# A change to a kernel

A Trainium2 kernel in raw Bass. Each change is traced through the code before it is run; then its result is given, and at the end why.

## The inputs

From the reference program:

~~~python
D_MODEL = 1024
BATCH = 1
SEQ = 128
DEPTH = 4
DEC_BATCH = 1
DEC_SEQ = 128
PAST_LEN = 128
GRID_W = 64
N_MIXERS = 4
N_LAYERS_FOURIER = (DEPTH + 3) // 4
N_LAYERS_NA = (DEPTH + 2) // 4
N_LAYERS_GMLP = (DEPTH + 1) // 4
N_LAYERS_SSD = DEPTH // 4
N_MOD = 6
EPS = 1e-6
NEG_INF = -1e30
FNET_GROUPS = 8
FNET_GROUP_DIM = D_MODEL // FNET_GROUPS
NA_HEADS = 16
NA_HEAD_DIM = D_MODEL // NA_HEADS
NA_WIN_ROWS_MAX = 8
NA_WIN_COLS = 16
NA_COL_BLOCK = 16
NA_COL_BAND = NA_COL_BLOCK + NA_WIN_COLS
CTX_Q_BLOCK = 128
GMLP_CHUNK = 128
GMLP_DFF = 2 * D_MODEL
GMLP_GROUPS = 8
GMLP_GROUP_DIM = GMLP_DFF // GMLP_GROUPS
SSD_D_INNER = 2 * D_MODEL
SSD_HEAD_DIM = 64
SSD_HEADS = SSD_D_INNER // SSD_HEAD_DIM
SSD_GROUPS = 8
SSD_STATE = 128
SSD_CONV = 4
SSD_CHUNK = 128
SSD_CONV_DIM = SSD_D_INNER + 2 * SSD_GROUPS * SSD_STATE
SSD_PROJ = SSD_D_INNER + SSD_CONV_DIM + 2 * SSD_HEADS
MOE_GROUPS = 4
MOE_EXPERTS_PER_GROUP = 4
MOE_EXPERTS = MOE_GROUPS * MOE_EXPERTS_PER_GROUP
~~~

The reference program's inputs, by name, type and shape:

~~~text
x_prompt: float32 [1, 128, 1024]
x_sample: float32 [1, 128, 1024]
cache_k: float32 [1, 1, 16, 128, 64]
cache_v: float32 [1, 1, 16, 128, 64]
state_ssm_fwd: float32 [1, 1, 32, 64, 128]
state_ssm_bwd: float32 [1, 1, 32, 64, 128]
c: float32 [1, 1024]
c_ctx: float32 [1024]
ada_w: float32 [4, 1024, 6144]
ada_b: float32 [4, 6144]
norm1_g: float32 [4, 1024]
norm2_g: float32 [4, 1024]
final_g: float32 [1024]
fnet_w_o: float32 [1, 1024, 1024]
na_w_qkv: float32 [1, 1024, 3072]
na_w_o: float32 [1, 1024, 1024]
na_rpb: float32 [1, 16, 15, 31]
gmlp_w_in: float32 [1, 1024, 4096]
gmlp_g_v: float32 [1, 2048]
gmlp_w_s: float32 [1, 8, 128, 128]
gmlp_b_s: float32 [1, 8, 128]
gmlp_w_out: float32 [1, 2048, 1024]
ssd_w_in: float32 [1, 1024, 6208]
ssd_conv_w: float32 [1, 4, 4096]
ssd_conv_b: float32 [1, 4096]
ssd_a_log: float32 [1, 2, 32]
ssd_dt_bias: float32 [1, 2, 32]
ssd_d_skip: float32 [1, 32]
ssd_g_norm: float32 [1, 2048]
ssd_w_out: float32 [1, 2048, 1024]
moe_w_gr: float32 [4, 1024, 4]
moe_b_gr: float32 [4, 4]
moe_w_er: float32 [4, 1024, 16]
moe_b_er: float32 [4, 16]
moe_w_gate: float32 [4, 16, 1024, 512]
moe_w_up: float32 [4, 16, 1024, 512]
moe_w_down: float32 [4, 16, 512, 1024]
~~~

## The kernel

This version passes the check below. Parts that the changes do not touch are left out, as marked.

~~~python
import numpy as np
import concourse.bass as bass
from concourse import mybir
from contextlib import ExitStack
FP32 = mybir.dt.float32
ALU = mybir.AluOpType
ACT = mybir.ActivationFunctionType
AX = mybir.AxisListType
P = 128
D = 1024
DC = D // P
S = 2
T = S * P
DEPTH = 4
EPS = 1e-6
RING = 4
SLOT_COLS = 512
# ... lines 18 to 20 left out
E = 16
EG = 4
FF = 512
NR = EG + E
GDFF = 2048
SG = 8
HPG = 4
SH = 32
XBC = 4096
# ... lines 30 to 35 stand in the diff
QUARTERS = 4
def ada_names(l, rounds=range(ROUNDS)):
    return [f"A{l}.{r}.{q}" for r in rounds for q in range(QUARTERS)]
# ... lines 39 to 44 left out
    head, after = late_ada(n)
# ... lines 46 to 61 left out
LOADS = [(n, w) for n in range(DEPTH) for w in MIX[n] + MOE]
AT = {nw: k for k, nw in enumerate(LOADS)}
# ... lines 64 to 77 left out
    room, before, use = [None] * len(LOADS), [None] * len(LOADS), [0] * len(LOADS)
    last, uses, entered = {}, [0] * (RING + 3), set()
# ... lines 80 to 98 left out
        last[b] = k
# ... lines 100 to 106 left out
VEC_AT, _n = {}, 0
for _name, _w in VECS:
# ... lines 109 to 115 stand in the diff
    with ctx:
        def sb(name, shape):
            return ctx.enter_context(nc.sbuf_tensor(name, shape, FP32))
        def sem(name):
            return ctx.enter_context(nc.semaphore(name))
        ring = sb("ring", [P, RING, DC * SLOT_COLS])
        hid = sb("hid", [P, S, D])
        xn = sb("xn", [P, S, D])
        at = sb("at", [P, DC, T])
# ... lines 125 to 128 left out
        condp = sb("condT", [P, DC, 32])
        biasT = sb("biasT", [P, 2, P])
        adarow = sb("adarow", [P, SLOT_COLS])
# ... lines 132 to 138 stand in the diff
        outtmp = sb("outtmp", [P, 2, SLOT_COLS])
        rt = sb("rt", [P, 24, S, EG])
        rlog = sb("rlog", [P, S, NR])
        rsel = sb("rsel", [P, S, EG, EG])
        posr = sb("posr", [P, S + 1, E])
        sel16 = sb("sel16", [P, S, E])
# ... lines 145 to 166 left out
        squares = [carve(10240, 1, D), carve(5376, 1, D)]
# ... lines 168 to 172 left out
        ft = carve(1024, DC, T)
# ... lines 174 to 179 left out
        oT = at
# ... lines 181 to 185 left out
        uT = carve(0, 16, T)
# ... lines 187 to 210 left out
        psum = ctx.enter_context(nc.psum_tensor("psum", [P, 8, 512], FP32))
        ps = [psum[:, i, :] for i in range(8)]
        def bank(i, *shape):
            v = ps[i][:, :int(np.prod(shape))]
            if len(shape) == 2:
                v = v.rearrange("p (a b) -> p a b", a=shape[0])
            elif len(shape) == 3:
                v = v.rearrange("p (a b c) -> p a b c", a=shape[0], b=shape[1])
            return v
# ... lines 220 to 222 left out
        def mat(name):
            return mats[:, MAT_AT[name], :]
# ... lines 225 to 233 left out
        slot_done = sem("slot_done")
        vecs_in, mats_in, consts_in = sem("vecs_in"), sem("mats_in"), sem("consts_in")
# ... lines 236 to 241 left out
        turn_mm, mod_ready = sem("turn_mm"), sem("mod_ready")
        finalg_in = sem("finalg_in")
        gsc_ready = sem("gsc_ready")
        gate_saved, gate_in = sem("gate_saved"), sem("gate_in")
# ... lines 246 to 252 stand in the diff
        sel_ready, pos_mm, ov_known = sem("sel_ready"), sem("pos_mm"), sem("ov_known")
        onehot_ready, gt_mm, gt_ev = sem("onehot_ready"), sem("gt_mm"), sem("gt_ev")
# ... lines 255 to 268 left out
        sp_mm, sp_ev = sem("spatial_mm"), sem("gated_ready")
# ... lines 270 to 281 left out
        h0_in = [sem("h0_in_even"), sem("h0_in_odd")]
# ... lines 283 to 289 stand in the diff
            return w[rows0:rows0 + D, cols].rearrange("(c p) n -> p c n", p=P)
# ... lines 291 to 293 left out
        def _(sp):
            def room_free(k):
                n = LOADS[k][0]
                if BEFORE[k] is not None:
                    sp.wait_ge(slot_done, BEFORE[k] + 1)
# ... lines 299 to 311 left out
            def dense_of(n, w):
# ... lines 313 to 320 left out
                src, j = {"Q": (a["na_w_qkv"], j), "I": (a["gmlp_w_in"], j), "X": (a["ssd_w_in"], 4 + j), "Z": (a["ssd_w_in"], j)}[kind]
                return block_of(src[0], 0, slice(j * SLOT_COLS, (j + 1) * SLOT_COLS))
            sp.dma_start(vecs[:, :], a["vecs"]).then_inc(vecs_in, 16)
            for k in ISSUE:
# ... lines 325 to 350 left out
                if w == f"D{LAST}.1":
                    sp.wait_ge(ov_known, n + 1)
                    flag = sp.value_load(ovi[0:1, 0:1], min_val=0, max_val=1)
                    with sp.If(flag > 0):
                        sp.wait_ge(v_go, 1 * n + 1)
                        with sp.Fori(0, E) as e:
                            for q, wn in enumerate(("moe_w_gate", "moe_w_up", "moe_w_down")):
# ... lines 358 to 362 left out
                                for h in range(2):
                                    c = 4 if q < 2 else 2
                                    dst = spill_w[h].rearrange("p (c n) -> p c n", c=c)
                                    src = rows[:, :, c * h:c * h + c, :].rearrange("o p c n -> p (o c) n")
# ... lines 367 to 370 left out
        def _(pool):
            pool.memset(condp[:, :, :], 0.0).then_inc(condp_zero, 1)
            def gate_spread(n, which):
                pool.wait_ge(ada_ev, 3 * n + which + 2)
                for h in range(2):
                    at0 = 64 * which + 32 * h
                    pool.dma_start(gate_rows[n, which][:, h * 512:(h + 1) * 512], gaterow[at0:at0 + S, :]).then_inc(gate_saved, 16)
                pool.wait_ge(gate_saved, 32 * (2 * n + which + 1))
                pool.dma_start(gate[:, which, :, :], gate_rows[n, which].partition_broadcast(P)).then_inc(gate_in, 16)
            for j in range(EG):
# ... lines 381 to 387 stand in the diff
                if n == 0:
                    gate_spread(0, 0)
                    gate_spread(0, 1)
                if l in small_in:
                    if n:
                        pool.wait_ge(h_ready, 8 * n)
# ... lines 394 to 479 left out
        def _(pe):
            def arrive(k):
                pe.wait_ge(full[ROOM[k]], (32 if ROOM[k] == RING + 2 else 16) * (USE[k] + 1))
# ... lines 483 to 487 left out
            def dense_tok(k, s, dst, src=at, c0=0, nk=DC, start=True, stop=True, cols=SLOT_COLS, wc0=0):
                for c in range(nk):
                    last = nc.tensor.matmul(dst, src[:, c0 + c, s * P:(s + 1) * P], slot(k)[:, wc0 + c, 0:cols],
                                            start=(start and c == 0), stop=(stop and c == nk - 1))
                return last
            def y_turned(u):
# ... lines 494 to 497 left out
                for c in range(2):
# ... lines 499 to 519 stand in the diff
                last = dense_tok(k, s, ps[out_bank(n, j, s)][:, :], xbcT, 4 * q, 4, q == 0, q == 3, wc0=4 * (q % 2))
                if s == 0 and q == 3:
                    last.then_inc(o_mm, 1)
                if s and q % 2:
                    last.then_inc(slot_done, 1)
            def ada_slot(n, w):
                l, r, q = (int(x) for x in w[1:].split("."))
                k = AT[n, w]
                arrive(k)
                if q == 0 and 3 * l + r:
                    pe.wait_ge(ada_ev, 3 * l + r)
                for c in range(2):
                    for g in range(4):
                        last = nc.tensor.matmul(ps[7][32 * g:32 * g + 32, :], condp[:, 2 * q + c, :],
                                                slot_rows(k)[:, c, g * SLOT_COLS:(g + 1) * SLOT_COLS],
                                                start=(q == 0 and c == 0), stop=False)
                last.then_inc(slot_done, 1)
                if q == QUARTERS - 1:
                    for m in range(4):
                        for g in range(4):
                            hh, i = divmod(l * NMOD * DC + r * 16 + g * 4 + m, 96)
                            last = nc.tensor.matmul(ps[7][32 * g:32 * g + 32, m * P:(m + 1) * P],
                                                    mats[0:96, MAT_AT["ident"], i:i + 1].to_broadcast([96, 32]),
                                                    biasT[0:96, hh, :], start=False, stop=(m == 3))
                    last.then_inc(ada_mm, 1)
            def ada_turned(l, r):
                pe.wait_ge(ada_ev, 3 * l + r + 1)
                if 3 * l + r:
                    pe.wait_ge(mod_ready, 3 * l + r)
                r0, r1 = ((0, P), (64, P), (0, 64))[r]
                g0, g1 = r0 // 32, r1 // 32
                chosen = mats[r0:r1, MAT_AT["ident"], :].rearrange("p (g i) -> p g i", g=4)[:, g0:g1, 0:S]
                turned = bank(6, NMOD * DC, S)[:, r * 16:(r + 1) * 16, :].rearrange("p (g m) s -> p g m s", g=4)
                for m in range(4):
                    last = nc.tensor.matmul(turned[:, g0:g1, m, :], adarow[r0:r1, m * P:(m + 1) * P], chosen, start=True, stop=True)
                last.then_inc(turn_mm, 1)
            def ada_after(n, j):
                if j in (1, 3):
# ... lines 558 to 575 stand in the diff
                at0 = VEC_AT["ada_b"][0] + 96 * hh
                last = nc.tensor.transpose(bank(5, 2, P)[0:96, hh, :], vecs[:, at0:at0 + 96], mat("ident"))
# ... lines 578 to 580 left out
            for n, l in enumerate(LAYERS):
# ... lines 582 to 590 left out
                if l == 0:
# ... lines 592 to 600 left out
                    def fourier_cols(u):
# ... lines 602 to 604 left out
                        for gi in range(2):
                            dst = bank(2 + u % 2, 2, P)[:, gi, :]
                            src = f1[:, u % 2, :].rearrange("p (g x c) -> p g x c", g=2, x=2)
                            nc.tensor.matmul(dst, src[:, gi, 0, :], mat("seq_c"), start=True, stop=False)
                            last = nc.tensor.matmul(dst, src[:, gi, 1, :], mat("seq_ns"), start=False, stop=True)
                        last.then_inc(f2_mm, 1)
                    for u in range(9):
# ... lines 612 to 615 left out
                        if u % 2 and u < 8:
# ... lines 617 to 623 stand in the diff
                        arrive(k)
                        if j < 4:
                            for mh in range(2):
# ... lines 627 to 631 left out
                                last.then_inc(slot_done if mh else qk_mm, 1)
# ... lines 633 to 642 left out
                            last = nc.tensor.transpose(bank(4 + h, 4, P)[:, c, :], kT[:, 4 * h + c, 0:P], mat("ident"))
# ... lines 644 to 682 left out
                    for i in range(U + 3):
# ... lines 684 to 686 left out
                            prob_transposes(i - 2)
# ... lines 688 to 694 stand in the diff
                        arrive(k)
# ... lines 696 to 708 left out
                    for g in range(SG):
                        if g >= 4:
                            pe.wait_ge(sp_ev, g - 3)
                        else:
                            pe.wait_ge(m_ev, 13 + g)
                        for ci in range(2):
                            for s in range(S):
                                c = 2 * g + ci
# ... lines 717 to 723 stand in the diff
                    for s in range(S):
                        last = dense_tok(k, s, ps[4][:, s * 64:(s + 1) * 64], cols=64)
                    last.then_inc(slot_done, 1)
# ... lines 727 to 770 left out
                        nc.tensor.transpose(ps[0][:, 0:P], xbcT[:, 2 * g, tok], mat("ident"))
                        nc.tensor.transpose(ps[0][:, P:2 * P], xbcT[:, 2 * g + 1, tok], mat("ident"))
                        nc.tensor.transpose(ps[0][:, 2 * P:3 * P], xbcT[:, 16 + g, tok], mat("ident"))
# ... lines 774 to 821 left out
                    pe.wait_ge(y_done, S * SG)
                    y_turned(S * SG - 1)
                    scan_map(n, 0, 1, 2)
# ... lines 825 to 863 stand in the diff
                    for t in range(2):
# ... lines 865 to 873 left out
                        last = nc.tensor.transpose(bank(3, S, P)[:, s, :], onehot_w[:, s, :], mat("ident"))
# ... lines 875 to 901 left out
                        last = nc.tensor.transpose(bank(2, 4, P)[:, c, :], actv[:, 0, c * P:(c + 1) * P], mat("ident"))
# ... lines 903 to 931 left out
                def spilled():
# ... lines 933 to 950 left out
                                last = nc.tensor.transpose(bank(2, 4, P)[:, c, :], actv[:, 0, c * P:(c + 1) * P], mat("ident"))
# ... lines 952 to 961 left out
                    pe.wait_ge(v_added, 33 * n + 2 * E + 1)
# ... lines 963 to 975 stand in the diff
                        gather(x + 1)
                    if x:
                        scatter(x - 1)
                    if x == LAST:
# ... lines 980 to 983 left out
                        with pe.Else():
                            pe.sem_inc(v_gu, 2 * E + 1)
# ... lines 986 to 990 left out
        def _(act):
# ... lines 992 to 997 left out
            def ada_evicted(l, r):
# ... lines 999 to 1003 left out
                elif r == 1:
# ... lines 1005 to 1007 left out
                    A(adarow[64:P, :], ps[7][64:P, :], ACT.Copy).then_inc(ada_ev, 1)
                else:
# ... lines 1010 to 1012 left out
                    A(gaterow[64:P, :], ps[7][64:P, :], ACT.Copy).then_inc(ada_ev, 1)
            def late_evicted(n, j):
                if j == 0:
                    ada_evicted(n, 1)
# ... lines 1017 to 1041 stand in the diff
                    ada_evicted(0, 0)
                norm_scaled(n, 0)
                if l == 0:
                    for u in range(8):
# ... lines 1046 to 1048 left out
                        A(f1[:, u % 2, :], ps[u % 2][:, :], ACT.Copy).then_inc(f1_ev, 1)
                    ada_evicted(0, 1)
                elif l == 1:
# ... lines 1052 to 1064 left out
                    for i in range(U + 2):
                        if i < U:
# ... lines 1067 to 1070 left out
                            for hh in range(2):
                                last = A(prob[:, i % 3, hh * w:(hh + 1) * w], ps[2 * (i % 2) + hh][:, 0:w], ACT.Exp,
                                         bias=nmax[:, i, hh:hh + 1], accum_out=esum[:, i, hh:hh + 1])
# ... lines 1074 to 1104 left out
                else:
# ... lines 1106 to 1143 left out
                    def y_square(s):
# ... lines 1145 to 1147 left out
                        A(at[:, :, :].rearrange("p a b -> p (a b)"), zs[:, s, :], ACT.Square,
                          accum_out=stat[:, 12 + s:13 + s]).then_inc(ysq, 1)
# ... lines 1150 to 1152 left out
                    def y_scaled(u):
                        s, g = divmod(u, SG)
                        act.wait_ge(yt_mm, u + 1)
                        for c in range(2):
                            last = A(xbcT[:, 2 * g + c, s * P:(s + 1) * P], ps[1 + u % 2][:, c * P:(c + 1) * P], ACT.Identity,
                                     scale=gn[:, 2 * g + c:2 * g + c + 1])
                        last.then_inc(yt_ev, 1)
                    for i in range(S * SG + 1):
# ... lines 1161 to 1169 left out
                        if 1 <= i <= SG:
# ... lines 1171 to 1173 left out
                            A(stout[:, (i - 1) % 2, :], ps[4][:, :], ACT.Copy).then_inc(off_ev, 1)
# ... lines 1175 to 1181 left out
                        if i >= 2:
                            y_scaled(i - 2)
# ... lines 1184 to 1201 stand in the diff
                        act.wait_ge(xg_mm, 2 * G + t + 1)
                        A(xg[:, x % 2, 4 * t:4 * t + 4, :], bank(4 + t, 4, P), ACT.Copy).then_inc(xg_ev, 1)
                    act.wait_ge(gt_mm, G + 1)
                    A(ghT[:, x % 3, :], ps[3][:, 0:T], ACT.Copy).then_inc(gt_ev, 1)
                def y_evicted(x):
                    act.wait_ge(slot_done, AT[n, f"D{x}.1"] + 1)
                    A(ysb[:, x % 2, :].rearrange("p (j n) -> p j n", j=2), psum[:, 6:8, :], ACT.Copy).then_inc(y_ev, 1)
                def spilled():
                    with act.Fori(0, E) as e:
                        for s in range(S):
                            act.wait_ge(v_gu, e * 2 + (33 * n + 2))
                            act.wait_ge(v_act, e * 2 + (33 * n + s + 1))
# ... lines 1214 to 1222 stand in the diff
                    A(sgl[:, 0, :], ps[0][:, :], ACT.Silu).then_inc(sg_ready, 1)
                    if x:
# ... lines 1225 to 1228 left out
                    A(actT[:, :, :], bank(2, 4, P), ACT.Copy).then_inc(actT_ev, 1)
# ... lines 1230 to 1242 left out
        def _(dve):
            V = nc.vector
            count = [0]
            def link(ins):
                count[0] += 1
                ins.then_inc(dve_chain, 1)
                dve.wait_ge(dve_chain, count[0])
# ... lines 1250 to 1253 left out
            def root_input(col_in, col_out, width, signal):
                link(V.tensor_scalar(stat[:, col_out:col_out + 1], stat[:, col_in:col_in + 1], 1.0 / width, EPS, ALU.mult, ALU.add))
                V.reciprocal(stat[:, col_out:col_out + 1], stat[:, col_out:col_out + 1]).then_inc(signal, 1)
            def norm_root(t, s):
                dve.wait_ge(sq_done, S * t + s + 1)
                root_input(s, 2 + s, D, var_ready)
            def norm_scale(t, s):
                dve.wait_ge(rstd_ready, S * t + s + 1)
                if t == 2 * len(LAYERS):
                    link(V.tensor_scalar(xn[:, s, :], hid[:, s, :], stat[:, 4 + s:5 + s], None, ALU.mult))
                    dve.wait_ge(finalg_in, 16)
# ... lines 1265 to 1280 stand in the diff
                if r == 0 and l >= 2:
                    dve.wait_ge(at_act, S * 2 * (l - 1))
                cols = (slice(0, 16), slice(24, 32), slice(32, 40))[r]
                V.tensor_copy(modt[:, cols, :], bank(6, NMOD * DC, S)[:, cols, :]).then_inc(mod_ready, 1)
                if r != 1:
                    w = r // 2
                    dve.wait_ge(mod_ready, 3 * l + r + 1)
                    g = vec("g1" if w == 0 else "g2")[:, l * DC:(l + 1) * DC]
                    V.scalar_tensor_tensor(gscs[l % 2][:, w, :, :], modt[:, (3 * w + 1) * DC:(3 * w + 2) * DC, :], 1.0,
                                           g.unsqueeze(2).to_broadcast([P, DC, S]), ALU.add, ALU.mult).then_inc(gsc_ready, 1)
# ... lines 1291 to 1297 stand in the diff
                        dve.wait_ge(o_mm, 2 * n + j + 1)
# ... lines 1299 to 1301 left out
                    if n == 3:
                        dve.wait_ge(yrstd, s + 1)
                        link(V.scalar_tensor_tensor(outtmp[:, i % 2, :], ps[out_bank(n, j, s)][:, :], stat[:, 16 + s:17 + s], gate[:, 0, s, cols],
                                                    ALU.mult, ALU.mult))
# ... lines 1306 to 1311 stand in the diff
                        norm_scale(t, s)
            def first_of_max(vals, m, tmp, onehot, signal=None):
                link(V.tensor_tensor(tmp, vals, m.to_broadcast([P, S, EG]), ALU.is_equal))
# ... lines 1315 to 1321 left out
            def route(n, l):
# ... lines 1323 to 1330 stand in the diff
                first_of_max(gl, one(0), R(3), R(4))
                link(V.tensor_tensor(rsel[:, :, :, :], by_group(rlog[:, :, EG:NR]),
                                     R(4).unsqueeze(3).to_broadcast([P, S, EG, EG]), ALU.mult))
                link(V.tensor_reduce(R(5), rsel[:, :, :, :].rearrange("p s g e -> p s e g"), AX.X, ALU.add))
                link(V.tensor_reduce(one(2), R(5), AX.X, ALU.max))
                V.tensor_tensor(R(6), R(5), one(2).to_broadcast([P, S, EG]), ALU.subtract).then_inc(rexp_in, 1)
# ... lines 1337 to 1343 left out
                V.tensor_tensor(by_group(sel16[:, :, :]), R(4).unsqueeze(3).to_broadcast([P, S, EG, EG]),
                                R(12).unsqueeze(2).to_broadcast([P, S, EG, EG]), ALU.mult).then_inc(sel_ready, 1)
# ... lines 1346 to 1350 left out
                link(V.tensor_tensor(R(13), R(13), one(5).to_broadcast([P, S, EG]), ALU.mult))
                link(V.tensor_tensor(by_group(w16[:, :, :]), R(4).unsqueeze(3).to_broadcast([P, S, EG, EG]),
# ... lines 1353 to 1359 stand in the diff
                link(V.tensor_scalar(spilt[:, 0:E], posr[:, S, :], float(CAP), None, ALU.is_gt))
                link(V.tensor_reduce(spilt[:, E:E + 1], spilt[:, 0:E], AX.X, ALU.max))
                V.tensor_copy(ovi[:, :], spilt[:, E:E + 1]).then_inc(ov_known, 1)
            def build_onehot(n, x):
# ... lines 1364 to 1372 left out
                V.tensor_tensor(heads(onehot_w[:, :, :]), heads(onehot[:, :, :]), of_pair(w16), ALU.mult).then_inc(onehot_ready, 1)
            for n, l in enumerate(LAYERS):
                if n == 0:
                    for s in range(S):
# ... lines 1377 to 1383 stand in the diff
                        dve.wait_ge(f2_mm, u + 1)
                        V.tensor_copy(ft[:, 2 * gp:2 * gp + 2, s * P:(s + 1) * P], bank(2 + u % 2, 2, P)).then_inc(ft_ready, 1)
                    modulation(0, 1)
# ... lines 1387 to 1390 left out
                    link(V.tensor_tensor(rpb, rpb, mat("na_mask").unsqueeze(1).to_broadcast([P, HEADS, P]), ALU.add))
# ... lines 1392 to 1448 left out
                else:
# ... lines 1450 to 1471 left out
                    for u in range(16):
# ... lines 1473 to 1475 left out
                        for tap, (o0, i0, w) in ((0, (2, 0, P - 2)), (1, (1, 0, P - 1)), (3, (0, 1, P - 1))):
                            for m in range(2):
                                c = 2 * u + m
                                x = xbcT[:, c, :].rearrange("p (s t) -> p s t", s=S)
                                src = bank(u % 4, 2, T)[:, m, :].rearrange("p (s t) -> p s t", s=S)
# ... lines 1481 to 1528 left out
                    for i in range(S * SG + 1):
# ... lines 1530 to 1533 left out
                        if i == 14:
# ... lines 1535 to 1546 stand in the diff
                    if PAIRS * n + x:
# ... lines 1548 to 1562 left out
                def spilled():
# ... lines 1564 to 1582 left out
                    dve.wait_ge(v_added, 33 * n + 2 * E + 1)
                dve.wait_ge(gate_in, 16 * (2 * n + 2))
# ... lines 1585 to 1590 stand in the diff
                    if x + 2 < PAIRS:
# ... lines 1592 to 1613 left out
_AS_GIVEN = ["x_prompt", "x_sample", "cache_v", "ada_w", "final_g", "fnet_w_o", "na_w_qkv", "na_w_o",
# ... lines 1615 to 1619 left out
def constant_matrices():
    i = np.arange(P)
    r, c = i[:, None], i[None, :]
    angle = 2 * np.pi * ((r * c) % P) / P
    grid_w, win = 64, 16
    qc, kc = r % grid_w, c % grid_w
# ... lines 1626 to 1632 stand in the diff
def lay_out(x):
    x = {k: np.asarray(v) for k, v in x.items()}
    arrays = {k: np.ascontiguousarray(x[k]) for k in _AS_GIVEN}
# ... lines 1636 to 1638 left out
              "conv_w": columns(x["ssd_conv_w"]), "conv_b": columns(x["ssd_conv_b"])}
# ... lines 1640 to 1646 stand in the diff
    arrays["rpb_band"] = np.ascontiguousarray(x["na_rpb"][0][:, rr, cc].transpose(1, 0, 2))
    arrays["cache_kT"] = np.ascontiguousarray(x["cache_k"][0, 0].reshape(DC, 2, P, HD).transpose(1, 3, 0, 2).reshape(P, DC, P))
    arrays["wsT"] = np.ascontiguousarray(x["gmlp_w_s"][0].transpose(2, 0, 1))
# ... lines 1650 to 1652 left out
def kernel(**inputs):
# ... lines 1654 to 1657 left out
    arrays = {f"in_{k}": v for k, v in given.items()}
# ... lines 1659 to 1663 left out
~~~

## The check

Each version is built for the chip and then run in the instruction-level simulator with its race detector on. The run must end, and the outputs must be finite and agree with the reference within bounds. A version can fail by a data race, a semaphore race, a deadlock, NaN or inf, wrong values, a read of memory that it has not written, or a refusal by the build. The simulator fills memory that was never written with NaN and refuses most reads of bytes that still belong to an earlier tile.

## Change 1, to the kernel above

~~~diff
--- before.py
+++ after.py
@@ -30,6 +30,7 @@
 ARENA = 15616
 LAYERS = (0, 1, 2, 3)
 CAP = 64
+LOGITS = 32
 PAIRS = E // 2
 ROUNDS = 3
 ROUND_COLS = NMOD * D // ROUNDS
@@ -109,7 +110,7 @@
     VEC_AT[_name] = (_n, _w)
     _n += _w
 VEC_COLS = _n
-MATS = ["ident", "ones", "t_le", "t_ge", "t_gt", "t_lt", "dft_c", "dft_s", "seq_c", "seq_ns", "na_mask", "iota"]
+MATS = ["ident", "ones", "t_le", "t_ge", "t_gt", "t_lt", "dft_c", "dft_s", "seq_c", "seq_ns", "na_mask", "iota", "fold"]
 MAT_AT = {m: i for i, m in enumerate(MATS)}
 def build(nc, a, o):
     ctx = ExitStack()
@@ -132,7 +133,8 @@
         gaterow = sb("gaterow", [P, SLOT_COLS])
         modts = [sb(f"modt{i}", [P, NMOD * DC, S]) for i in range(2)]
         gscs = [sb(f"gsc{i}", [P, 2, DC, S]) for i in range(2)]
-        wr = sb("wr", [P, DEPTH, DC, NR])
+        wr = sb("wr", [P, DEPTH, DC, LOGITS])
+        parts = sb("parts", [P, S, P])
         rbias = sb("rbias", [P, DEPTH, NR])
         first = sb("first", [P, EG])
         stat = sb("stat", [P, 32])
@@ -246,7 +248,7 @@
         sq_done, var_ready, rstd_ready, xn_ready = sem("sq_done"), sem("var_ready"), sem("rstd_ready"), sem("xn_ready")
         tr_mm, at_act, at_dve = sem("tr_mm"), sem("at_act"), sem("at_dve")
         o_mm, h_ready = sem("o_mm"), sem("h_ready")
-        route_mm = sem("route_mm")
+        parts_mm, parts_ev, route_mm = sem("parts_mm"), sem("parts_ev"), sem("route_mm")
         rexp = sem("router_exp_ready")
         rexp_in = sem("router_exp_in")
         tok_mm, tok_ev = sem("tok_mm"), sem("tok_ev")
@@ -283,7 +285,7 @@
         ysq, yvar, yrstd, yt_mm, yt_ev = sem("y_sq"), sem("y_var"), sem("y_rstd"), sem("yT_mm"), sem("yT_ready")
         kv_out, fin_ready, fin_out = sem("kv_out"), sem("fin_ready"), sem("fin_out")
         def out_bank(n, j, s):
-            return ((5, 6), (7, 3))[j][s] if n == 3 else (4, 2)[j] + s
+            return (((4, 5), (2, 3)), ((4, 5), (6, 3)), ((4, 5), (6, 3)), ((5, 6), (7, 3)))[n][j][s]
         def row_bank(x, i):
             return {LAST - 1: (4, 5, 0, 1), LAST: (2, 3, 4, 5)}.get(x, (6, 7, 1, 2))[i]
         def block_of(w, rows0, cols):
@@ -381,7 +383,7 @@
                 pool.memset(first[:, j:j + 1], float(EG - j)).then_inc(pool_chain, 1)
             pool.wait_ge(f1_mm, 1)
             pool.dma_start(wr[:, :, :, 0:EG], a["wgr"]).then_inc(consts_in, 16)
-            pool.dma_start(wr[:, :, :, EG:NR], a["wer"]).then_inc(consts_in, 16)
+            pool.dma_start(wr[:, :, :, EG:LOGITS], a["wer"]).then_inc(consts_in, 16)
             pool.dma_start(rbias[:, :, 0:EG], a["moe_b_gr"].partition_broadcast(P)).then_inc(consts_in, 16)
             pool.dma_start(rbias[:, :, EG:NR], a["moe_b_er"].partition_broadcast(P)).then_inc(consts_in, 16)
             for n, l in enumerate(LAYERS):
@@ -499,21 +501,27 @@
                     last = nc.tensor.transpose(ps[1 + u % 2][:, c * P:(c + 1) * P],
                                                zs[:, s, (2 * g + c) * P:(2 * g + c + 1) * P], mat("ident"))
                 last.then_inc(yt_mm, 1)
-            def out_proj(n, src, halves):
+            def first_map():
                 for j in range(2):
-                    for kk in range(halves):
-                        k = AT[n, f"O{j * halves + kk}"]
-                        arrive(k)
-                        if n == 2:
-                            pe.wait_ge(sp_ev, SG // 2 * (kk + 1))
-                        for s in range(S):
-                            last = dense_tok(k, s, ps[out_bank(n, j, s)][:, :], src, kk * DC, DC, kk == 0, kk == halves - 1)
-                            if kk == halves - 1 and s == 0:
-                                last.then_inc(o_mm, 1)
-                        last.then_inc(slot_done, 1)
-                    if n == 0:
-                        for q in (2 * j, 2 * j + 1):
-                            ada_slot(0, f"A0.2.{q}")
+                    k = AT[0, f"O{j}"]
+                    arrive(k)
+                    for s in range(S):
+                        last = dense_tok(k, s, ps[out_bank(0, j, s)][:, :], ft)
+                        if s == 0:
+                            last.then_inc(o_mm, 1)
+                    last.then_inc(slot_done, 1)
+                    for q in (2 * j, 2 * j + 1):
+                        ada_slot(0, f"A0.2.{q}")
+            def map_part(n, s, j, kk, src, halves):
+                k = AT[n, f"O{j * halves + kk}"]
+                arrive(k)
+                if n == 2 and s == 0:
+                    pe.wait_ge(sp_ev, SG // 2 * (kk + 1))
+                last = dense_tok(k, s, ps[out_bank(n, j, s)][:, :], src, kk * DC, DC, kk == 0, kk == halves - 1)
+                if s:
+                    last.then_inc(slot_done, 1)
+                elif kk == halves - 1:
+                    last.then_inc(o_mm, 1)
             def scan_map(n, s, j, q):
                 k = AT[n, f"O{2 * j + q // 2}"]
                 arrive(k)
@@ -558,18 +566,35 @@
                     ada_turned(n, (j + 1) // 2)
                 for w in late_ada(n)[1].get(j, []):
                     ada_slot(n, w)
+            def stream_turned(n, which, s):
+                pe.wait_ge(xn_ready, S * (2 * n + which) + s + 1)
+                for h in range(2):
+                    for c in range(4):
+                        last = nc.tensor.transpose(bank(2 * s + h, 4, P)[:, c, :],
+                                                   xn[:, s, (4 * h + c) * P:(4 * h + c + 1) * P], mat("ident"))
+                    last.then_inc(tr_mm, 1)
             def norm_transposes(n, which):
-                t = 2 * n + which
                 for s in range(S):
-                    pe.wait_ge(xn_ready, S * t + s + 1)
-                    for h in range(2):
-                        for c in range(4):
-                            last = nc.tensor.transpose(bank(2 * s + h, 4, P)[:, c, :],
-                                                       xn[:, s, (4 * h + c) * P:(4 * h + c + 1) * P], mat("ident"))
-                        last.then_inc(tr_mm, 1)
+                    stream_turned(n, which, s)
                     if n and which == 0:
                         for w in late_ada(n)[0][s + 1:s + 2]:
                             ada_slot(n, w)
+            def stream_logits(n, s):
+                pe.wait_ge(at_act, S * (2 * n + 1) + s + 1)
+                pe.wait_ge(at_dve, S * (2 * n + 1) + s + 1)
+                for r in range(2):
+                    for g in range(4):
+                        last = nc.tensor.matmul(ps[4][LOGITS * g:LOGITS * (g + 1), s * P:(s + 1) * P], wr[:, LAYERS[n], 4 * r + g, :],
+                                                at[:, 4 * r + g, s * P:(s + 1) * P], start=(r == 0), stop=(r == 1))
+                last.then_inc(parts_mm, 1)
+            def stream_folded(n, s):
+                pe.wait_ge(parts_ev, S * n + s + 1)
+                nc.tensor.matmul(bank(5, S, NR)[:, s, :], parts[:, s, :], mat("fold")[:, 0:NR], start=True, stop=True).then_inc(route_mm, 1)
+            def stream_tokens(n, s):
+                for h in range(2):
+                    for c in range(4):
+                        last = nc.tensor.transpose(bank(2 * s + h, 4, P)[:, c, :], at[:, 4 * h + c, s * P:(s + 1) * P], mat("ident"))
+                    last.then_inc(tok_mm, 1)
             pe.wait_ge(vecs_in, 16)
             pe.wait_ge(mats_in, 16)
             for hh in range(2):
@@ -617,7 +642,7 @@
                             ada_slot(0, f"A0.1.{u // 2}")
                     ada_turned(0, 1)
                     pe.wait_ge(ft_ready, 8)
-                    out_proj(n, ft, 1)
+                    first_map()
                 elif l == 1:
                     for j in range(6):
                         k = AT[n, f"Q{j}"]
@@ -688,7 +713,11 @@
                         if i >= 3:
                             weighted_values(i - 3)
                     pe.wait_ge(ot_ready, U)
-                    out_proj(n, oT, 1)
+                    map_part(n, 0, 0, 0, oT, 1)
+                    map_part(n, 0, 1, 0, oT, 1)
+                    map_part(n, 1, 0, 0, oT, 1)
+                    stream_turned(n, 1, 0)
+                    map_part(n, 1, 1, 0, oT, 1)
                 elif l == 2:
                     for i, j in enumerate(V_FIRST):
                         k = AT[n, f"I{j}"]
@@ -717,7 +746,14 @@
                                 last = nc.tensor.matmul(bank(g % 4, 2, T)[:, ci, s * P:(s + 1) * P],
                                                         vg[:, s, c * P:(c + 1) * P], wsT[:, g, :], start=True, stop=True)
                         last.then_inc(sp_mm, 1)
-                    out_proj(n, uT, 2)
+                    for kk in range(2):
+                        for j in range(2):
+                            map_part(n, 0, j, kk, uT, 2)
+                    for j in range(2):
+                        if j:
+                            stream_turned(n, 1, 0)
+                        for kk in range(2):
+                            map_part(n, 1, j, kk, uT, 2)
                 else:
                     k = AT[n, "DT"]
                     arrive(k)
@@ -825,39 +861,41 @@
                     scan_map(n, 0, 1, 3)
                     pe.wait_ge(yt_ev, S * SG)
                     for j in range(2):
+                        if j:
+                            stream_turned(n, 1, 0)
                         for q in range(4):
                             scan_map(n, 1, j, q)
-                if 0 < n < 3:
+                if n == 0:
+                    norm_transposes(n, 1)
+                    ada_turned(0, 2)
+                    pe.wait_ge(consts_in, 16 * 4)
+                    stream_logits(n, 0)
+                    stream_logits(n, 1)
+                    stream_folded(n, 0)
+                    stream_folded(n, 1)
+                    stream_tokens(n, 0)
+                    stream_tokens(n, 1)
                     for q in range(3):
-                        ada_slot(n, f"A{n + 1}.0.{q}")
-                norm_transposes(n, 1)
-                if n == 0:
-                    ada_turned(0, 2)
-                pe.wait_ge(at_act, S * (2 * n + 2))
-                pe.wait_ge(at_dve, S * (2 * n + 2))
-                if n == 0:
-                    pe.wait_ge(consts_in, 16 * 4)
-                for s in range(S):
-                    for c in range(DC):
-                        last = nc.tensor.matmul(bank(4, S, NR)[:, s, :], at[:, c, s * P:(s + 1) * P], wr[:, l, c, :],
-                                                start=(c == 0), stop=(c == DC - 1))
-                last.then_inc(route_mm, 1)
-                for s in range(S):
-                    for h in range(2):
-                        for c in range(4):
-                            last = nc.tensor.transpose(bank(2 * s + h, 4, P)[:, c, :], at[:, 4 * h + c, s * P:(s + 1) * P], mat("ident"))
-                        last.then_inc(tok_mm, 1)
-                if n < 3:
-                    for q in range(0 if n == 0 else 3, QUARTERS):
-                        ada_slot(n, f"A{n + 1}.0.{q}")
+                        ada_slot(n, f"A1.0.{q}")
+                else:
+                    stream_logits(n, 0)
+                    if n < 3:
+                        for q in range(2):
+                            ada_slot(n, f"A{n + 1}.0.{q}")
+                    stream_folded(n, 0)
+                    stream_turned(n, 1, 1)
+                    stream_tokens(n, 0)
+                    stream_logits(n, 1)
+                    stream_folded(n, 1)
+                    stream_tokens(n, 1)
+                    if n < 3:
+                        ada_slot(n, f"A{n + 1}.0.2")
                 pe.wait_ge(sel_ready, n + 1)
-                nc.tensor.matmul(bank(5, S + 1, E)[:, 0, :], mat("t_lt"), sel16[:, 0, :], start=True, stop=True)
-                nc.tensor.matmul(bank(5, S + 1, E)[:, 1, :], mat("t_lt"), sel16[:, 1, :], start=True, stop=False)
-                nc.tensor.matmul(bank(5, S + 1, E)[:, 1, :], mat("ones"), sel16[:, 0, :], start=False, stop=True)
-                nc.tensor.matmul(bank(5, S + 1, E)[:, 2, :], mat("ones"), sel16[:, 0, :], start=True, stop=False)
-                nc.tensor.matmul(bank(5, S + 1, E)[:, 2, :], mat("ones"), sel16[:, 1, :], start=False, stop=True).then_inc(pos_mm, 1)
-                if n < 3:
-                    ada_turned(n + 1, 0)
+                nc.tensor.matmul(bank(4, S + 1, E)[:, 0, :], mat("t_lt"), sel16[:, 0, :], start=True, stop=True)
+                nc.tensor.matmul(bank(4, S + 1, E)[:, 1, :], mat("t_lt"), sel16[:, 1, :], start=True, stop=False)
+                nc.tensor.matmul(bank(4, S + 1, E)[:, 1, :], mat("ones"), sel16[:, 0, :], start=False, stop=True)
+                nc.tensor.matmul(bank(4, S + 1, E)[:, 2, :], mat("ones"), sel16[:, 0, :], start=True, stop=False)
+                nc.tensor.matmul(bank(4, S + 1, E)[:, 2, :], mat("ones"), sel16[:, 1, :], start=False, stop=True).then_inc(pos_mm, 1)
                 def gather(x):
                     G = PAIRS * n + x
                     pe.wait_ge(onehot_ready, G + 1)
@@ -963,13 +1001,17 @@
                 pe.wait_ge(tok_ev, 4 * (n + 1))
                 gather(0)
                 if n < 3:
-                    pe.wait_ge(mod_ready, 3 * (n + 1) + 1)
+                    ada_slot(n, f"A{n + 1}.0.3")
                 for x in range(PAIRS):
                     gate_product(x)
                     up_product(x)
                     if x:
+                        if x == 1 and n < 3:
+                            pe.wait_ge(mod_ready, 3 * (n + 1) + 1)
                         down_product(x - 1)
                     else:
+                        if n < 3:
+                            ada_turned(n + 1, 0)
                         gather(1)
                     act_transposes(x)
                     if 0 < x < LAST:
@@ -1017,25 +1059,34 @@
                 elif j == 2:
                     ada_evicted(n, 2)
             act.wait_ge(x_in, 32)
+            def stream_stats(n, which, s):
+                t = 2 * n + which
+                if t:
+                    act.wait_ge(h_ready, 8 * n + ((2 if n else 3, 4)[s] if which else (-2, 0)[s]))
+                if s or t:
+                    act.wait_ge(sq_done, S * t + s)
+                A(squares[which if n else 1][:, 0, :], hid[:, s, :], ACT.Square, accum_out=stat[:, s:s + 1]).then_inc(sq_done, 1)
+                act.wait_ge(var_ready, S * t + s + 1)
+                A(stat[:, 4 + s:5 + s], stat[:, 2 + s:3 + s], ACT.Sqrt).then_inc(rstd_ready, 1)
             def norm_stats(n, which):
-                t = 2 * n + which
                 for s in range(S):
-                    if t:
-                        act.wait_ge(h_ready, 8 * n + ((2 if n == 3 else 3, 4)[s] if which else (-2, 0)[s]))
-                    if s or t:
-                        act.wait_ge(sq_done, S * t + s)
-                    A(squares[which if n else 1][:, 0, :], hid[:, s, :], ACT.Square, accum_out=stat[:, s:s + 1]).then_inc(sq_done, 1)
-                    act.wait_ge(var_ready, S * t + s + 1)
-                    A(stat[:, 4 + s:5 + s], stat[:, 2 + s:3 + s], ACT.Sqrt).then_inc(rstd_ready, 1)
-            def norm_scaled(n, which):
+                    stream_stats(n, which, s)
+            def stream_scaled(n, which, s):
                 t = 2 * n + which
                 act.wait_ge(gsc_ready, 2 * n + which + 1)
+                act.wait_ge(tr_mm, 4 * t + 2 * s + 1)
+                for c in range(4):
+                    last = A(at[:, c, s * P:(s + 1) * P], bank(2 * s, 4, P)[:, c, :], ACT.Identity,
+                             scale=gscs[n % 2][:, which, c, s:s + 1], bias=modts[n % 2][:, 3 * which * DC + c, s:s + 1])
+                last.then_inc(at_act, 1)
+            def norm_scaled(n, which):
                 for s in range(S):
-                    act.wait_ge(tr_mm, 4 * t + 2 * s + 1)
-                    for c in range(4):
-                        last = A(at[:, c, s * P:(s + 1) * P], bank(2 * s, 4, P)[:, c, :], ACT.Identity,
-                                 scale=gscs[n % 2][:, which, c, s:s + 1], bias=modts[n % 2][:, 3 * which * DC + c, s:s + 1])
-                    last.then_inc(at_act, 1)
+                    stream_scaled(n, which, s)
+            def stream_tokens(n, s):
+                for h in range(2):
+                    act.wait_ge(tok_mm, 4 * n + 2 * s + h + 1)
+                    A(xn[:, s, :].rearrange("p (c q) -> p q c", c=DC)[:, h * 64:(h + 1) * 64, :],
+                      ps[2 * s + h].rearrange("p (q c) -> p q c", c=DC), ACT.Copy).then_inc(tok_ev, 1)
             for n, l in enumerate(LAYERS):
                 norm_stats(n, 0)
                 if n == 0:
@@ -1184,18 +1235,21 @@
                     y_scaled(S * SG - 1)
                     y_square(1)
                     y_root(1)
-                norm_stats(n, 1)
                 if n == 0:
+                    norm_stats(n, 1)
                     ada_evicted(0, 2)
-                norm_scaled(n, 1)
+                    norm_scaled(n, 1)
+                else:
+                    for s in range(S):
+                        stream_stats(n, 1, s)
+                        stream_scaled(n, 1, s)
+                    stream_tokens(n, 0)
                 for r in range(2):
                     act.wait_ge(rexp_in, 2 * n + r + 1)
                     A(rt[:, 2 + 5 * r, :, :], rt[:, 1 + 5 * r, :, :], ACT.Exp).then_inc(rexp, 1)
-                for s in range(S):
-                    for h in range(2):
-                        act.wait_ge(tok_mm, 4 * n + 2 * s + h + 1)
-                        A(xn[:, s, :].rearrange("p (c q) -> p q c", c=DC)[:, h * 64:(h + 1) * 64, :],
-                          ps[2 * s + h].rearrange("p (q c) -> p q c", c=DC), ACT.Copy).then_inc(tok_ev, 1)
+                if n == 0:
+                    stream_tokens(n, 0)
+                stream_tokens(n, 1)
                 def gathered(x):
                     G = PAIRS * n + x
                     for t in range(2):
@@ -1214,9 +1268,9 @@
                             A(sgl[:, 0, :], ps[s][:, :], ACT.Silu).then_inc(v_sg, 1)
                             act.wait_ge(v_t, e * 2 + (33 * n + s + 2))
                             A(vactT[:, :, :], bank(2, 4, P), ACT.Copy).then_inc(v_t_ev, 1)
+                gathered(0)
                 if n < 3:
                     ada_evicted(n + 1, 0)
-                gathered(0)
                 for x in range(PAIRS):
                     act.wait_ge(slot_done, AT[n, f"G{x}.1"] + 1)
                     act.wait_ge(act_ready, PAIRS * n + x)
@@ -1265,16 +1319,18 @@
                     V.tensor_tensor(xn[:, s, :], xn[:, s, :], finalg[:, 0, :], ALU.mult).then_inc(fin_ready, 1)
                 else:
                     V.tensor_scalar(xn[:, s, :], hid[:, s, :], stat[:, 4 + s:5 + s], None, ALU.mult).then_inc(xn_ready, 1)
-            def modulate(n, which):
+            def stream_modulated(n, which, s):
                 t = 2 * n + which
                 dve.wait_ge(gsc_ready, t + 1)
-                for s in range(S):
-                    dve.wait_ge(tr_mm, 4 * t + 2 * s + 2)
-                    for c in range(4, DC):
-                        last = V.tensor_scalar(at[:, c, s * P:(s + 1) * P], bank(2 * s + 1, 4, P)[:, c - 4, :],
-                                               gscs[n % 2][:, which, c, s:s + 1], modts[n % 2][:, 3 * which * DC + c, s:s + 1],
-                                               ALU.mult, ALU.add)
-                    last.then_inc(at_dve, 1)
+                dve.wait_ge(tr_mm, 4 * t + 2 * s + 2)
+                for c in range(4, DC):
+                    last = V.tensor_scalar(at[:, c, s * P:(s + 1) * P], bank(2 * s + 1, 4, P)[:, c - 4, :],
+                                           gscs[n % 2][:, which, c, s:s + 1], modts[n % 2][:, 3 * which * DC + c, s:s + 1],
+                                           ALU.mult, ALU.add)
+                last.then_inc(at_dve, 1)
+            def parts_copied(n, s):
+                dve.wait_ge(parts_mm, S * n + s + 1)
+                V.tensor_copy(parts[:, s, :], ps[4][:, s * P:(s + 1) * P]).then_inc(parts_ev, 1)
             def modulation(l, r):
                 modt = modts[l % 2]
                 dve.wait_ge(turn_mm, 3 * l + r + 1)
@@ -1291,7 +1347,7 @@
             def add_mixer(n, k_last):
                 t = 2 * n + 1
                 for i in range(2 * S):
-                    s, j = divmod(i, 2) if n == 3 else (i % 2, i // 2)
+                    s, j = divmod(i, 2) if n else (i % 2, i // 2)
                     if s:
                         dve.wait_ge(slot_done, k_last[j] + 1)
                     else:
@@ -1306,6 +1362,10 @@
                     else:
                         link(V.tensor_tensor(outtmp[:, i % 2, :], ps[out_bank(n, j, s)][:, :], gate[:, 0, s, cols], ALU.mult))
                     V.tensor_tensor(hid[:, s, cols], hid[:, s, cols], outtmp[:, i % 2, :], ALU.add).then_inc(h_ready, 1)
+                    if n and i == 2:
+                        stream_modulated(n, 1, 0)
+                    if n and i == 3:
+                        parts_copied(n, 0)
                     if j == 1:
                         norm_root(t, s)
                         dve.wait_ge(h_ready, 8 * n + i + 1)
@@ -1323,8 +1383,8 @@
                 R = lambda q: rt[:, q, :, :]
                 one = lambda q: rt[:, 16 + q, :, 0:1]
                 by_group = lambda v: v.rearrange("p s (g e) -> p s g e", g=EG)
-                dve.wait_ge(route_mm, n + 1)
-                link(V.tensor_tensor(rlog[:, :, :], bank(4, S, NR), rbias[:, l, :].unsqueeze(1).to_broadcast([P, S, NR]), ALU.add))
+                dve.wait_ge(route_mm, S * (n + 1))
+                link(V.tensor_tensor(rlog[:, :, :], bank(5, S, NR), rbias[:, l, :].unsqueeze(1).to_broadcast([P, S, NR]), ALU.add))
                 gl = rlog[:, :, 0:EG]
                 link(V.tensor_reduce(one(0), gl, AX.X, ALU.max))
                 V.tensor_tensor(R(1), gl, one(0).to_broadcast([P, S, EG]), ALU.subtract).then_inc(rexp_in, 1)
@@ -1353,7 +1413,7 @@
                                      R(13).unsqueeze(2).to_broadcast([P, S, EG, EG]), ALU.mult))
                 dve.wait_ge(sel_ready, n + 1)
                 dve.wait_ge(pos_mm, n + 1)
-                link(V.tensor_copy(posr[:, :, :], bank(5, S + 1, E)))
+                link(V.tensor_copy(posr[:, :, :], bank(4, S + 1, E)))
                 link(V.scalar_tensor_tensor(place[:, :, :], posr[:, 0:S, :], 1.0, sel16[:, :, :], ALU.add, ALU.mult))
             def spill_known(n):
                 link(V.scalar_tensor_tensor(wspill[:, :, :], place[:, :, :], float(CAP), w16[:, :, :], ALU.is_gt, ALU.mult))
@@ -1377,7 +1437,8 @@
                         norm_root(0, s)
                         norm_scale(0, s)
                     modulation(0, 0)
-                modulate(n, 0)
+                for s in range(S):
+                    stream_modulated(n, 0, s)
                 if l == 0:
                     for u in range(8):
                         s, gp = divmod(u, 4)
@@ -1535,12 +1596,15 @@
                             y_root_input(0)
                     y_root_input(1)
                     add_mixer(n, [AT[n, "O1"], AT[n, "O3"]])
-                modulate(n, 1)
+                if n == 0:
+                    stream_modulated(n, 1, 0)
+                stream_modulated(n, 1, 1)
+                if n == 0:
+                    parts_copied(n, 0)
+                parts_copied(n, 1)
                 route(n, l)
                 build_onehot(n, 0)
                 spill_known(n)
-                if n < 3:
-                    modulation(n + 1, 0)
                 def activated(x):
                     dve.wait_ge(sg_ready, PAIRS * n + x + 1)
                     dve.wait_ge(slot_done, AT[n, f"U{x}.1"] + 1)
@@ -1585,6 +1649,8 @@
                 build_onehot(n, 1)
                 for x in range(PAIRS):
                     activated(x)
+                    if x == 0 and n < 3:
+                        modulation(n + 1, 0)
                     if x:
                         for i in range(4):
                             add_rows(x - 1, i)
@@ -1626,7 +1692,7 @@
     w0 = np.clip(qc - win // 2, 0, grid_w - win)
     m = {"iota": c + 0 * r, "ident": r == c, "ones": r >= 0 * c, "t_le": r <= c, "t_ge": r >= c, "t_gt": r > c, "t_lt": r < c,
          "dft_c": np.cos(angle), "dft_s": np.sin(angle), "seq_c": np.cos(angle) / P, "seq_ns": -np.sin(angle) / P,
-         "na_mask": np.where((kc >= w0) & (kc < w0 + win), 0.0, -1e30)}
+         "na_mask": np.where((kc >= w0) & (kc < w0 + win), 0.0, -1e30), "fold": r % LOGITS == c}
     return np.ascontiguousarray(np.stack([np.broadcast_to(m[k], (P, P)).astype(np.float32) for k in MATS], 1))
 def columns(x):
     return np.asarray(x).reshape(-1, P).T
@@ -1640,7 +1706,8 @@
     arrays["vecs"] = np.ascontiguousarray(np.concatenate([packed[k] for k, _ in VECS], 1))
     arrays["mats"] = constant_matrices()
     arrays["wgr"] = np.ascontiguousarray(x["moe_w_gr"].reshape(DEPTH, DC, P, EG).transpose(2, 0, 1, 3))
-    arrays["wer"] = np.ascontiguousarray(x["moe_w_er"].reshape(DEPTH, DC, P, E).transpose(2, 0, 1, 3))
+    arrays["wer"] = np.concatenate([x["moe_w_er"].reshape(DEPTH, DC, P, E).transpose(2, 0, 1, 3),
+                                    np.zeros((P, DEPTH, DC, LOGITS - NR), np.float32)], 3)
     i = np.arange(P)
     rr = (i[None, :] // 64) - (i[:, None] // 64) + 7
     cc = np.clip((i[None, :] % 64) - (i[:, None] % 64), -15, 15) + 15
~~~

### Trace

1. The diff, in order.
- `LOGITS = 32`; matrix `fold`; `wr` widened from 20 to 32 columns; new `parts` [128, 2, 128]; semaphores `parts_mm`, `parts_ev`.
- `out_bank`: n=1,2 become j0 (4,5), j1 (6,3); n=0 and n=3 keep their values.
- The `wer` DMA fills columns 4:32.
- PE: `out_proj` splits into `first_map` and `map_part`. Norm transposes, logits, fold and token transposes become per-stream functions. Layers 1 to 3 put `stream_turned(n, 1, 0)` before the last map of stream 1.
- PE: positions move from bank 5 to bank 4, and logits land in bank 5. `ada_slot` q=3 follows `gather(0)`; `ada_turned(n+1, 0)` moves to x=0 and its `mod_ready` wait to x=1.
- ACT: per-stream stats, scaling and token copies; `ada_evicted` follows `gathered(0)`.
- DVE: `stream_modulated`, `parts_copied`, new `add_mixer` order, later `modulation`.
- Host: `fold`, and `wer` padded with zeros.

2. Shapes and fold. `np.zeros((P, DEPTH, DC, LOGITS - NR))` adds 32-20 = 12 columns to 16, giving 28, and the destination `EG:LOGITS` has 28. Each `wr` operand is [128, 32] and its output is partitions 32g to 32g+31 of bank 4. g=3 ends at 128. Chunks 4r+g cover 0..7. The fold is `parts[:, s, :]` transposed times `r % LOGITS == c`, which sums partitions c, 32+c, 64+c, 96+c for c<20. The arithmetic is right. The printed growth is 1536 + 1024 + 512 bytes per partition; the total cannot be formed because allocations are left out.

3. Accumulation bits in bank 4. For s=0, r=0 starts each quadrant and r=1 adds. For s=1 the start clears bits of the same bank and quadrants, but the s=0 group is already stopped; the Trainium skill's PSUM page says only bits are cleared, not data. Bank 5 receives two single-matmul groups, which is harmless for the same reason.

4. Do slot counts still follow load order? n=1: stream 0 uses O0, O1 without releasing; stream 1 releases O0, then O1. n=2: stream 0 takes O0, O2, O1, O3; stream 1 releases O0, O1, O2, O3. Four slots are held at once, and `RING = 4`. `scan_map` in n=3 also holds O0..O3 through stream 0. The room assignment and `ISSUE` are left out, so no finding can be drawn there. The ada slots keep the order q0, q1, q2, q3, then G0, since `gather(0)` uses no ring slot. For n=2, `sp_ev` is waited to 4 for kk=0 and 8 for kk=1, which matches chunks 0..7 and 8..15.

5. Can layer 1 deadlock around `stream_turned(1, 1, 0)`? It needs `xn_ready` ≥ 2*3+0+1 = 7. DVE i=0 and i=1 wait `o_mm` 3 and 4, given by maps (0,0) and (0,1). ACT waits `h_ready` 8+2 = 10, met after i=1, and squares; DVE then norms and raises `xn_ready`. DVE i=2 waits for the O0 release, issued before the transposes. `stream_modulated` waits `tr_mm` 14, given by them. Map (1,1) then releases O1 for i=3. `parts_copied(1, 0)` waits `parts_mm` 3, from `stream_logits`, which needs `at_act` and `at_dve` 7; neither depends on i=3's completion. No cycle.

6. `oT = at` in layer 1: does scaling overwrite a live operand? Scaling of stream 0 writes columns 0:128 while map (1,1) reads columns 128:256. The stream 0 maps precede the transposes on PE, where matmuls complete in order, and ACT and DVE wait `tr_mm`. Closed. In layer 3, `y_square(1)` writes all of `at`, but DVE writes it only after i=2 has waited `yrstd` 2. Closed too. Arena scratch at 5376 lies above `uT`, which ends at 4096.

7. Banks in layers 1 to 3. Bank 4 was read at i=0, before `at_dve`. Fold 0 writes bank 5 after `parts_ev`, which DVE raises after reading bank 5 at i=2 (n=1,2) or i=0 (n=3). Stream 1 transposes use 2 and 3 after `xn_ready`, later than the bank 3 read at i=3. Between logits 0 and logits 1 stands `stream_folded(n, 0)` with `pe.wait_ge(parts_ev, S * n + s + 1)`. So the DVE copy of bank 4 has finished before PE writes that bank again. Positions in bank 4 follow `sel_ready`. Whether bank 6 is free when map (0,1) starts rests on mixer lines left out.

8. Moved ada work. PE `ada_turned(n+1, 0)` waits `ada_ev`; ACT evicts after `gathered(0)`, whose inputs and whose q=3 slot are issued earlier on PE. DVE reads bank 6 in `modulation` after `activated(0)`. PE waits `mod_ready` 3(n+1)+1 at x=1, before `down_product(0)` writes banks 6 and 7. Closed.

9. Layer 0 has a different PE order:
`stream_logits(n, 0)`, `stream_logits(n, 1)`, `stream_folded(n, 0)`, `stream_folded(n, 1)`.
Logits 0 waits `at_act` and `at_dve` 3; logits 1 waits 4 and 4. DVE runs `stream_modulated(0, 1, 0)`, `stream_modulated(0, 1, 1)`, then `parts_copied(0, 0)`, which waits `parts_mm` ≥ 1 and reads `ps[4][:, 0:128]`. Is logits 1 held until that read ends? Its only waits are `at_act` and `at_dve` 4. The value 4 of `at_dve` is raised before the DVE copy. The first `parts_ev` wait on PE comes after logits 1 has been issued.

10. Timing of the pair: the last matmul of logits 0 raises `parts_mm` to 1. DVE then reads bank 4, columns 0:128, all four quadrants. PE's next instructions are eight matmuls into bank 4, columns 128:256, all four quadrants. No wait lies between the two engines in either direction. The bytes are disjoint, so a byte-only comparison would find nothing. The PSUM page of the Trainium skill, however, says a TensorE write and a VectorE read of one bank and quadrant at once collide even at different columns, and asks for guarding by bank and quadrant. The DVE wait on `parts_mm` 1 covers logits 0 only.

11. Could another wait save it? Between the two logits calls PE passes nothing else, and `consts_in` comes before both. On DVE, nothing before `parts_copied(0, 0)` waits for `parts_mm` 2. `parts_copied(0, 1)` waits for 2 but comes later. The suspicion does not close. Layers 1 to 3 are protected by the wait in step 7; layer 0 is not.

12. Later places in layer 0: fold 0 writes bank 5 after `add_mixer`'s reads, ordered through `at_dve`. `route` waits `route_mm` 2, so it reads bank 5 after both folds. Token transposes use banks 0 to 3, whose scaling reads ended before `at_act` and `at_dve` 4. All closed.

13. Weighing. Values, counts and waits agree wherever they are printed. The one open access is DVE's read of bank 4 in layer 0 beside PE's second logits group in the same bank and quadrants. It is met in the first layer, and nothing orders it on any schedule. The forecast is a PSUM bank conflict reported as a data race. The remaining doubt is whether the detector works by bank or by bytes, and the unseen ring assignment.

Verdict before the run: it fails with a data race (chance of passing: 27 in 100).

### Result

The version failed with a data race.

~~~text
PsumBankConflict: PSUM bank conflict (core 0): PE WRITE(psum) and the earlier DVE READ(psum) both use PSUM bank 4, partitions 0-31, and nothing orders them: the earlier instruction is DVE instruction #50 and engine PE is only synchronized with DVE instructions through #49.
Prior Instruction I-9068 : DVE TensorCopy wait:S[parts_mm]>=1 out=[dt.float32@parts_set:[[256, 128], [1, 128]]] in=[dt.float32@psum_set+2048:[[4096, 128], [1, 128]]]  update:S[parts_ev]++1
Current Instruction I-1463 :  PE Matmult wait:S[at_dve]>=4 out=[dt.float32@psum_set+2176:[[4096, 32], [1, 128]]] in=[dt.float32@at_set+128:[[2048, 128], [1, 128]], dt.float32@wr_set:[[1024, 128], [1, 32]]] start_tensor_calc=True stop_tensor_calc=False tile_size=(128, 32) tile_position=(0, 0) 
~~~

## Trying a fix

Steps 9 to 11 found it. DVE instruction #50 is `parts_copied(0, 0)`, released by `parts_mm` >= 1; the PE matmul waiting for `at_dve` >= 4 opens `stream_logits(0, 1)` in bank 4. `stream_folded(n, 0)` between the logits calls supplies the missing `parts_ev` wait, as in layers 1 to 3.

~~~diff
--- before.py
+++ after.py
@@ -871,6 +871,6 @@
                     pe.wait_ge(consts_in, 16 * 4)
                     stream_logits(n, 0)
+                    stream_folded(n, 0)
                     stream_logits(n, 1)
-                    stream_folded(n, 0)
                     stream_folded(n, 1)
                     stream_tokens(n, 0)
~~~

Fold 0 waits for `parts_ev` 1, so the DVE read of bank 4 ends before logits 1 start there. No cycle arises: all transposes that `stream_modulated(0, 1, 1)` needs are issued earlier, and `parts_copied(0, 0)` needs only logits 0. Counts and space stay the same. The remaining risk is a second fault in layers 1 to 3, chiefly bank 6 at map (0,1), whose earlier users are left out. Chance of passing: 80 in 100.

The patched version passed the check.

The run confirms that the bank 4 conflict is gone and that no second fault shows in the simulator; the patched version was not run on a chip. The patch cures the fault. It gives up the overlap of the second logits group with the copy of the first in layer 0. A `pe.wait_ge(parts_ev, 1)` before `stream_logits(n, 1)` in the layer 0 branch would supply the same order. The doubt about bank 6 rested on left-out lines.

## Why change 1 failed

The deciding rule is in the Trainium skill's PSUM page: TensorE and VectorE may not use one bank and quadrant at once, disjoint columns included. On a chip an overlap raises `PSUM_COLLISION` and mostly gives the reader wrong data, so harm is possible (not run). Before the change, `route_mm` rose only after both streams' logits, and DVE read the bank after that.

The trace in hindsight. The verdict was right, and steps 9 to 11 decided it.

Step 7 has false words. It says, under layers 1 to 3, "Bank 4 was read at i=0". That holds for n=1 and n=2 only: `out_bank` gives bank 5 for n=3, j=0, s=0, and none of the four layer 3 mixer outputs lies in bank 4. The printed reader of bank 4 there is ACT's copy into `stout`, which ACT issues before it raises the `at_act` that `stream_logits` waits for. The verdict does not rest on those words.

Steps 4 and 7 left ring assignment and layer 1 to 3 mixer banks to left-out lines; the patched version, identical there, settles these for the simulator.

To carry over. When a change puts two PE groups in different columns of one PSUM bank and another engine evacuates the first, check by bank and quadrant, in every layer's issue order, that the second group waits for that read or the read waits for both groups.
